# A change to a kernel

A Trainium2 kernel in raw Bass. Each change is traced through the code before it is run; then its result is given, and at the end why.

## The inputs

From the reference program:

~~~python
D_MODEL = 1024
BATCH = 1
SEQ = 1024
DEPTH = 1
DEC_BATCH = 8
DEC_SEQ = 4
PAST_LEN = 2048
PAGE_SIZE = 128
HEAD_DIM = 64
N_HEADS = 8
N_KV_HEADS = 2
GROUP = N_HEADS // N_KV_HEADS
ATTN_WIDTH = N_HEADS * HEAD_DIM
KV_WIDTH = N_KV_HEADS * HEAD_DIM
CMP_BLOCK = 64
CMP_HIDDEN = 128
SEL_BLOCK = CMP_BLOCK
N_SEL = 16
WINDOW = 512
WIN_QBLOCK = 128
SEL_QBLOCK = 64
ROT_DIM = HEAD_DIM // 4
ROPE_THETA = 500000.0
RNN_WIDTH = D_MODEL - ATTN_WIDTH
RNN_BLOCKS = 8
RNN_BLOCK_W = RNN_WIDTH // RNN_BLOCKS
CONV_W = 4
LRU_C = 8.0
D_FF = ((8 * D_MODEL + 3 * 256 - 1) // (3 * 256)) * 256
IN_COLS = 2 * RNN_WIDTH + ATTN_WIDTH + 6 * KV_WIDTH + 3 * N_HEADS
ATTN_SCALE = HEAD_DIM ** -0.5
EPS = 1e-6
NEG_INF = -1e30
FORCE_SCORE = 1e4
kernel_name = 'hymba_rglru_nsa_adaln_step'
~~~

The reference program's inputs, by name, type and shape:

~~~text
x_prompt: float32 [1, 1024, 1024]
x_sample: float32 [8, 4, 1024]
cache_cmp_kv: float32 [1, 160, 128, 2, 2, 64]
cache_sel_kv: float32 [1, 160, 128, 2, 2, 64]
state_win_kv: float32 [1, 8, 512, 2, 2, 64]
state_conv: float32 [1, 8, 3, 512]
state_lru_h: float32 [1, 8, 512]
page_table: int32 [8, 16]
c_prompt: float32 [1, 1024]
c_sample: float32 [8, 1024]
ln1_g: float32 [1, 1024]
ln2_g: float32 [1, 1024]
w_ada: float32 [1, 1024, 6144]
b_ada: float32 [1, 6144]
w_in: float32 [1, 1024, 2328]
conv_w: float32 [1, 4, 512]
conv_b: float32 [1, 512]
lru_wa: float32 [1, 8, 64, 64]
lru_ba: float32 [1, 512]
lru_wx: float32 [1, 8, 64, 64]
lru_bx: float32 [1, 512]
lru_lambda: float32 [1, 512]
cmp_pe: float32 [1, 2, 64, 64]
cmp_w1: float32 [1, 2, 64, 64, 128]
cmp_w2: float32 [1, 2, 128, 64]
gn_rnn: float32 [1, 512]
gn_attn: float32 [1, 512]
w_out: float32 [1, 1024, 1024]
w_gate: float32 [1, 1024, 2816]
w_up: float32 [1, 1024, 2816]
w_down: float32 [1, 2816, 1024]
final_g: float32 [1024]
~~~

## The kernel

This version passes the check below. Parts that the changes do not touch are left out, as marked.

~~~python
import math
from contextlib import ExitStack
import numpy as np
import concourse.bass as bass
from concourse import mybir
F32 = mybir.dt.float32
I32 = mybir.dt.int32
ALU = mybir.AluOpType
ACT = mybir.ActivationFunctionType
AX = mybir.AxisListType.X
ds = bass.ds
P = 128
D_MODEL = 1024
SEQ = 1024
DEC_BATCH = 8
DEC_SEQ = 4
PAST_LEN = 2048
PAGE_SIZE = 128
N_PAGES = PAST_LEN // PAGE_SIZE
HEAD_DIM = 64
N_HEADS = 8
N_KV = 2
GROUP = N_HEADS // N_KV
ATTN_WIDTH = N_HEADS * HEAD_DIM
KV_WIDTH = N_KV * HEAD_DIM
BLOCK = 64
CMP_HIDDEN = 128
N_SEL = 16
WINDOW = 512
ROT_DIM = HEAD_DIM // 4
HALF = ROT_DIM // 2
ROPE_THETA = 500000.0
RNN_WIDTH = D_MODEL - ATTN_WIDTH
RNN_BLOCK_W = RNN_WIDTH // 8
CONV_W = 4
LRU_C = 8.0
D_FF = ((8 * D_MODEL + 3 * 256 - 1) // (3 * 256)) * 256
SCALE = HEAD_DIM ** -0.5
EPS = 1e-6
NEG = -1e30
KD = D_MODEL // P
RS = DEC_BATCH * DEC_SEQ
ROWS = SEQ + RS
TILES = SEQ // P
NG = 3
GR = ROWS // NG
KR = RNN_WIDTH // P
KA = ATTN_WIDTH // P
KF = D_FF // P
COND = 1 + DEC_BATCH
KV_COLS = 6 * KV_WIDTH
NAT_COLS = KV_COLS + 3 * N_HEADS
Q_COL = 2 * RNN_WIDTH
NAT_COL = Q_COL + ATTN_WIDTH
NBP = SEQ // BLOCK
NBS = PAST_LEN // BLOCK
SG = DEC_BATCH // 4
BT = DEC_BATCH // SG
QR = N_KV * DEC_SEQ * GROUP
TP = PAST_LEN // P
WP = WINDOW // P
L_CHUNK = 8
N_LCH = BLOCK // L_CHUNK
ROWF = L_CHUNK * 2 * KV_WIDTH
NFREE = N_SEL - 3
NCAND = NBS - 2
VEC = {}
# ... lines 68 to 73 left out
N_VEC = _at
class Steps:
    def __init__(self, eng, sem):
        self.eng, self.sem, self.base, self.n = eng, sem, 0, 0
    def done(self, ins):
        ins.then_inc(self.sem, 1)
        self.n += 1
    def fence(self):
        self.eng.wait_ge(self.sem, self.base + self.n)
    def then(self, ins):
        self.done(ins)
        self.fence()
    def enter(self, i, per):
        self.start, self.per = self.base + self.n, per
        self.base, self.n = self.start + i * per, 0
    def leave(self, trips):
        assert self.n == self.per, (self.n, self.per)
        self.base, self.n = self.start + trips * self.per, 0
def bcast(ap, axis, n):
    v = ap.unsqueeze(axis)
    shape = list(v.shape)
    shape[axis] = n
    return v.to_broadcast(shape)
def constants():
# ... lines 98 to 101 left out
    pos = np.concatenate([np.arange(SEQ), np.tile(PAST_LEN + np.arange(DEC_SEQ), DEC_BATCH)]).astype(f)
# ... lines 103 to 141 left out
class Ctx:
    def __init__(self, nc, stack, dram):
        self.nc, self.stack, self.dram, self.made = nc, stack, dram, []
        self.psum = stack.enter_context(nc.psum_tensor("banks", [P, 8 * 512], F32))
        self.ps = [self.psum[:, j * 512:(j + 1) * 512] for j in range(8)]
    def sems(self, names):
        made = [self.nc.alloc_semaphore(name=n) for n in names.split()]
        self.made += made
        return made
    def recycle(self):
        self.nc.clear_and_free_semaphores(self.made)
        self.made = []
        self.nc.all_engine_barrier()
def sb(nc, stack, name, shape, dt=F32):
    return stack.enter_context(nc.sbuf_tensor(name, shape, dt))
WC = 4
LATE_WC = 1
EARLY = 2 * KD
def factor_sums(pe, out, w, cT):
    for c in range(KD):
        m = pe.matmul(out, lhsT=cT[:, c, :], rhs=w[:, c, :], start=(c == 0), stop=(c == KD - 1))
    return m
def turn_factors(pe, bank, at, nat, ident, n):
    for m in range(n):
        r = pe.matmul(bank[:, ds(at * COND + m * COND, COND)], lhsT=nat[:, m * P:(m + 1) * P], rhs=ident[0:COND, 0:COND],
                      start=True, stop=True)
    return r
# ... lines 169 to 192 left out
        def _(sp):
            sp.dma_start(ident[:, :], d["ident"]).then_inc(ident_loaded, 16)
            sp.dma_start(c_nat[0:1, :], d["c_prompt"]).then_inc(cond_loaded, 16)
            sp.dma_start(c_nat[1:COND, :], d["c_sample"]).then_inc(cond_loaded, 16)
            for j in range(2):
                sp.dma_start(x_nat[:, 4 * j:4 * j + 4, :],
                             d["x_prompt"][0, 4 * j * P:(4 * j + 4) * P, :].rearrange("(t p) n -> p t n", p=P)
                             ).then_inc(x_loaded[j], 16)
            sp.dma_start(x_nat[0:RS, TILES, :], d["x_sample"].rearrange("b s n -> (b s) n")).then_inc(x_loaded[2], 16)
            for q in range(EARLY // WC):
                sp.dma_start(w[q], w_view[:, :, q * WC * P:(q + 1) * WC * P]).then_inc(w_loaded[q], 16)
# ... lines 204 to 301 left out
def norm_rows(k, tag, parts, sources, outs, adaln=None):
# ... lines 303 to 307 left out
    NPART = len(parts)
# ... lines 309 to 370 left out
def copy_chunk(dst):
    def take(dve, s, i, p, banks, tmp):
        for g in range(NG):
            r = dve.tensor_copy(dst[:, ds(i * 2 + p, 1), g * GR:(g + 1) * GR], banks[g].unsqueeze(1))
            if g < NG - 1:
                s.done(r)
        return r
    take.per = 2 * (NG - 1)
    return take
def rg_lru(k, z_in, z_gate, vec, state, mods, cT, ident):
    nc, ps, d = k.nc, k.ps, k.dram
    SLOTS = KR
# ... lines 383 to 388 left out
    LATE = 6 * KD - EARLY
    ROUNDS = LATE // LATE_WC // SLOTS
    V = {n: vec[:, a:b] for n, (a, b) in VEC.items()}
    LAST = 3 + 3 * DEC_BATCH + 1 + DEC_BATCH
# ... lines 393 to 402 left out
        last = sb(nc, st, "last", [P, KR, LAST])
# ... lines 404 to 426 left out
        def _(pool):
            pool.memset(wa[:, :, :, :], 0.0).then_inc(cleared, 1)
        @block.tensor
        def _(pe):
            def factors(i, p):
                pe.wait_ge(ada_loaded[p], i * 16 + 16)
                pe.wait_ge(ada_copied, i * SLOTS + p + 1)
                factor_sums(pe, ps[6][p % 2 * 32:p % 2 * 32 + COND, 0:LATE_WC * P], w_ada[p], cT).then_inc(ada_summed, 1)
            def turn(i, p):
                pe.wait_ge(ada_copied, i * SLOTS + p + 3)
                turn_factors(pe, ps[7], i * (SLOTS * LATE_WC) + p * LATE_WC, f_nat[:, p, :], ident, LATE_WC).then_inc(ada_turned, 1)
# ... lines 438 to 468 left out
            def take_factors(count):
                for _ in range(count):
                    n = next(blocks)
                    act.wait_ge(ada_summed, SLOTS + n + 1)
                    act.wait_ge(ada_turned, n + 1)
                    act.activation(f_nat[:, n % SLOTS, :], ps[6][n % 2 * 32:n % 2 * 32 + COND, 0:LATE_WC * P], ACT.Copy
                                   ).then_inc(ada_copied, 1)
# ... lines 476 to 566 left out
def keys_and_values(k, hT, qT, qR, kvn, kT, gates, q_plain, q_rot, k_new, v_new, gate_rows, ident, kv_stored):
# ... lines 568 to 572 left out
    HN = NAT_COLS // 2
    T9 = TILES + 1
    with ExitStack() as st:
# ... lines 576 to 583 left out
        def rows_of(t):
            return min(P, ROWS - t * P)
# ... lines 586 to 672 left out
        def _(dve):
# ... lines 674 to 711 left out
            T = [tmp[:, j, :].rearrange("p (t h n) -> p t h n", h=N_KV, n=HALF) for j in range(4)]
# ... lines 713 to 734 left out
def compress(k, ck_s, cv_s, ck_p, cv_p, ident, page_rows, space):
# ... lines 736 to 744 left out
    NPB = NBP + 1
    counts = [P, P, NPB]
    LP = L_CHUNK // 2
    STEPS = (SG + 1) * LP
    TRIPS = N_LCH // 2
    AHEAD = STEPS + 1
# ... lines 751 to 765 left out
        def turn_of(v):
            return v // LP, v % LP
        def source(v, p):
            g, l = turn_of(v)
            n = counts[g]
            buf = (rows[g][p] if g < SG else prows[p][:, :])[0:n, :].rearrange("p (l c n) -> p l c n", c=2, n=KV_WIDTH)
            return buf[:, 2 * l:2 * l + 2], n
        def sums(g, c):
            n = 2 * counts[g]
            return ps[c][:, g * n:(g + 1) * n] if g < SG else ps[2][:, c * n:(c + 1) * n]
# ... lines 776 to 793 left out
        def _(pool):
            pool.memset(zero[:, :], 0.0).then_inc(zero_set, 1)
            pool.memset(w2k[:, :, :], 0.0).then_inc(w2_clear, 1)
            for n in range(N_LCH):
                p = n % 2
                if n >= 2:
                    pool.wait_ge(multiplied, (n - 1) * STEPS + AHEAD)
                for g in range(SG):
                    pool.indirect_dma_start(rows[g][p], None, cmp_rows,
                                            bass.IndirectOffsetOnAxis(ap=page_rows[:, g, n:n + 1], axis=0)
                                            ).then_inc(rows_loaded[g][p], 16)
# ... lines 805 to 864 left out
        def copy_turn(eng, copy, copied, e, i, p, v):
            at = p * STEPS + v
            n = counts[turn_of(v)[0]]
            eng.wait_ge(turned, i * (2 * STEPS) + at + 1)
            eng.wait_ge(multiplied, i * (2 * STEPS) + at - 1 + AHEAD)
            for h in range(N_KV):
                copy(zt[at % 2][e * HEAD_DIM:(e + 1) * HEAD_DIM, :, h * n:(h + 1) * n],
                     ps[4 + 2 * (at % 2) + e][h * HEAD_DIM:(h + 1) * HEAD_DIM, 0:2 * n].rearrange("p (c n) -> p c n", c=2)
                     ).then_inc(copied, 1)
        @block.scalar
        def _(act):
            with act.Fori(0, TRIPS) as i:
                for p in range(2):
                    for v in range(STEPS):
                        copy_turn(act, lambda o, x: act.activation(o, x, ACT.Copy), copied_a, 1, i, p, v)
            act.wait_ge(bias_ready, 1)
            for c in range(2):
                for g in range(SG + 1):
                    dst = hid[:, c, g, :] if g < SG else hid_p[:, c, :]
                    act.activation(dst, sums(g, c), ACT.Gelu_apprx_tanh, bias=bias[:, c:c + 1]
                                   ).then_inc(hid_ready, 1)
# ... lines 886 to 904 left out
def prompt_attention(k, qT, qR, kvn, kT, gates, ck_p, cv_p, attn, ident):
# ... lines 906 to 911 left out
    WT = WINDOW // P
    units = [(t, h, br) for t in range(TILES) for h in range(N_KV) for br in (1, 2)]
    tiles_of = [list(range(t + 1)) if br == 1 else list(range(max(0, t - WT), t + 1)) for t, h, br in units]
    U = len(units)
# ... lines 916 to 918 left out
    HT = TILES // 2
    with ExitStack() as st:
# ... lines 921 to 923 left out
        Q = [sb(nc, st, f"q_rot{h}", [P, SEQ]) for h in range(N_KV)]
        QC = [sb(nc, st, f"q_plain{h}", [P, SEQ]) for h in range(N_KV)]
# ... lines 926 to 937 left out
        def _(sp):
            sp.dma_start(diag[:, :], d["mask_diag"]).then_inc(masks_loaded, 16)
            sp.dma_start(tail[:, :], d["mask_tail"]).then_inc(masks_loaded, 16)
            sp.dma_start(cmask[:, :, :].rearrange("p t n -> p (t n)"), d["mask_cmp"]).then_inc(masks_loaded, 16)
            sp.wait_ge(v_clear, 1)
            for j in range(HT * N_KV):
                sp.dma_start(vx[j * NBP:(j + 1) * NBP, j, :], cv_p[:, (j % N_KV) * HEAD_DIM:(j % N_KV + 1) * HEAD_DIM]
                             ).then_inc(v_spread, 16)
        @block.gpsimd
        def _(pool):
            pool.memset(vx[:, :, :], 0.0).then_inc(v_clear, 1)
# ... lines 949 to 1022 left out
                        turn(u - 2)
                    if u >= 3:
                        pv(u - 3)
        @block.scalar
        def _(act):
            with act.Fori(0, KA) as i:
                def exp(u):
                    act.wait_ge(max_ready, i * U + u + 1)
                    if u >= 2:
                        act.wait_ge(turned0, i * U + u - 1)
                        if second[u - 2]:
                            act.wait_ge(turned1, i * C1 + upto[u - 2])
                    n = len(tiles_of[u]) * P
                    if u >= 4:
                        act.wait_ge(merged, i * U + u - 3)
                    act.activation(probs[u % 2][:, 0:n], psum[:, (u % 2) * 1024:(u % 2) * 1024 + n], ACT.Exp,
                                   bias=nmax[:, u % 4:u % 4 + 1], accum_out=den[:, u % 4:u % 4 + 1]).then_inc(probs_ready, 1)
                def copy(u):
                    act.wait_ge(turned0, i * U + u + 1)
                    if u >= 2:
                        act.wait_ge(out_summed, i * U + u - 1)
                    n = min(len(tiles_of[u]), 4) * P
                    act.activation(pT[u % 2][:, 0:n], ps[4][:, 0:n], ACT.Copy).then_inc(copied0, 1)
                act.wait_ge(cmp_shifted, i + 1)
                act.activation(cs[:, :, :, :], cs[:, :, :, :], ACT.Exp).then_inc(cmp_exp, 1)
                for u in range(U + 2):
                    if u < U:
                        exp(u)
                    if u >= 2:
                        copy(u - 2)
        @block.vector
        def _(dve):
            s = Steps(dve, stepped)
            for h in range(N_KV):
                other = slice((1 - h) * HEAD_DIM, (2 - h) * HEAD_DIM)
                s.done(dve.memset(Q[h][other, :], 0.0))
                s.done(dve.memset(QC[h][other, :], 0.0))
            s.fence()
            dve.wait_ge(masks_loaded, 48)
            for dst, src in ((diag_b, diag), (tail_b, tail), (ident_b, ident)):
                dve.tensor_copy(dst[:, :], src[:, :]).then_inc(masks_cast, 1)
            per = 2 + 7 + 2 * U
            with dve.Fori(0, KA) as i:
                s.enter(i, per)
                def top(u):
                    dve.wait_ge(scored, i * U + u + 1)
                    if u >= 4:
                        dve.wait_ge(probs_ready, i * U + u - 3)
                    n = len(tiles_of[u]) * P
                    dve.tensor_reduce(nmax[:, u % 4:u % 4 + 1], psum[:, (u % 2) * 1024:(u % 2) * 1024 + n], AX, ALU.max,
                                      negate=True).then_inc(max_ready, 1)
                def copy(u):
                    if second[u]:
                        dve.wait_ge(turned1, i * C1 + upto[u])
                        if u >= 2:
                            dve.wait_ge(out_summed, i * U + u - 1)
                        n = len(tiles_of[u]) * P
                        dve.tensor_copy(pT[u % 2][:, 512:n], ps[5][:, 0:n - 512]).then_inc(copied1, 1)
                def merge(u):
                    t, h, br = units[u]
                    j = slice(u % 4, u % 4 + 1)
                    dve.wait_ge(probs_ready, i * U + u + 1)
                    s.then(dve.reciprocal(coef[:, j], den[:, j]))
                    s.then(dve.tensor_tensor(coef[:, j], coef[:, j], gsel[:, t, br, h:h + 1], ALU.mult))
                    dve.wait_ge(out_summed, i * U + u + 1)
                    out = attn[:, t, ds(i * HEAD_DIM + h * GROUP * HEAD_DIM, HEAD_DIM)]
                    if u:
                        dve.wait_ge(merged, i * U + u)
                    dve.scalar_tensor_tensor(out, ps[6 + u % 2][:, 0:HEAD_DIM], coef[:, j], out, ALU.mult, ALU.add
                                             ).then_inc(merged, 1)
                for h in range(N_KV):
                    part = slice(h * HEAD_DIM, (h + 1) * HEAD_DIM)
                    for dst, src in ((Q, qR), (QC, qT)):
                        dve.tensor_scalar(dst[h][part, :], src[part, ds(i, 1), 0:SEQ].rearrange("p a n -> p (a n)"), SCALE,
                                          None, ALU.mult).then_inc(staged, 1)
                for h in range(N_KV):
                    s.done(dve.tensor_copy(gsel[:, :, :, h], gates[:, 0:TILES, :].rearrange("p t (b h) -> p t b h", b=3)[
                        :, :, :, ds(i + h * GROUP, 1)].rearrange("p t b h -> p t (b h)")))
                dve.wait_ge(cmp_scored, i + 1)
                scores = ps[6][:, 0:TILES * N_KV * NBP].rearrange("p (t h n) -> p t h n", h=N_KV, n=NBP)
                s.then(dve.tensor_tensor(cs[:, :, :, :], scores, bcast(cmask[:, :, :], 2, N_KV), ALU.add))
                s.then(dve.tensor_reduce(cst[:, 0, :, :], cs[:, :, :, :], AX, ALU.max))
                s.then(dve.tensor_scalar(cst[:, 0, :, :], cst[:, 0, :, :], -1e29, None, ALU.max))
                dve.tensor_tensor(cs[:, :, :, :], cs[:, :, :, :], bcast(cst[:, 0, :, :], 3, NBP), ALU.subtract
                                  ).then_inc(cmp_shifted, 1)
                dve.wait_ge(cmp_exp, i + 1)
                s.then(dve.tensor_reduce(cst[:, 1, :, :], cs[:, :, :, :], AX, ALU.add))
                s.then(dve.tensor_scalar(cst[:, 1, :, :], cst[:, 1, :, :], 1e-30, None, ALU.max))
                s.then(dve.reciprocal(cst[:, 1, :, :], cst[:, 1, :, :]))
                s.then(dve.tensor_tensor(cst[:, 1, :, :], cst[:, 1, :, :], gsel[:, :, 0, :], ALU.mult))
                dve.tensor_tensor(cs[:, :, :, :], cs[:, :, :, :], bcast(cst[:, 1, :, :], 3, NBP), ALU.mult
                                  ).then_inc(cmp_probs, 1)
                top(0)
                top(1)
                dve.wait_ge(cmp_turned, i + 1)
                dve.tensor_copy(cT[:, :, :], ps[7][:, 0:2 * P].rearrange("p (a n) -> p a n", a=2)).then_inc(cmp_copied, 1)
                for j in range(2):
                    dve.wait_ge(cmp_summed, i * 2 + j + 1)
                    for h in range(N_KV):
                        r = dve.tensor_copy(attn[:, j * HT:(j + 1) * HT, ds(i * HEAD_DIM + h * GROUP * HEAD_DIM, HEAD_DIM)],
                                            ps[6 + j][:, :].rearrange("p (t h n) -> p t h n", h=N_KV, n=HEAD_DIM)[:, :, h, :])
                        r.then_inc(cmp_merged if h else merged_half, 1)
                dve.wait_ge(cmp_merged, i * 2 + 2)
                dve.wait_ge(merged_half, i * 2 + 2)
                for u in range(2, U + 3):
                    if u < U:
                        top(u)
                    if u < U + 2:
                        copy(u - 2)
                    if u >= 3:
                        merge(u - 3)
                s.leave(KA)
            dve.wait_ge(merged, KA * U)
def sample_attention(k, q_plain, q_rot, k_new, v_new, gate_rows, ck_s, cv_s, page_parts, attn, ident, space, win_space,
                     score_space):
    nc, ps, d = k.nc, k.ps, k.dram
    (masks_loaded, kv_loaded, win_loaded, consts_set, misc_summed, misc_taken, k_turned, k_copied_v, k_copied_a, k_used,
     chunk_taken, exp_ready, exp_done, cmp_norm, probs_scaled, p_turned, p_copied_v, p_copied_a, p_used, kv_used, opened, out_done,
     out_taken, out_stored, out_back, stepped) = k.sems(" ".join("s7_" + n for n in (
         "masks_loaded kv_loaded win_loaded consts_set misc_summed misc_taken k_turned k_copied_v k_copied_a k_used "
         "chunk_taken exp_ready exp_done cmp_norm probs_scaled p_turned p_copied_v p_copied_a p_used kv_used opened out_done "
         "out_taken out_stored out_back stepped").split()))
    NS, NW = PAST_LEN + RS, WINDOW + RS
    CH = 5
    UN = CH * BT
    TURNS = [("cmp", 0, 0, False), ("win", 0, 4, False), ("win", 4, 1, True)] + [
        ("sel", 4 * j, 4, False) for j in range(4)] + [("sel", 16, 1, True)]
    NT = len(TURNS)
    SLOTTED = [0, 1, 2, NT - 1]
    NU = len(SLOTTED)
    MISC = 4
    runs = d["cache_sel_kv"][0].rearrange("a (r t) c h d -> (a r) (t c h d)", t=TP)
    with ExitStack() as st:
        kv = sb(nc, st, "past_kv", [P, BT, TP, 2 * KV_WIDTH])
        wkv = win_space[:, 0:BT * WP * 2 * KV_WIDTH].rearrange("p (b t n) -> p b t n", b=BT, t=WP)
        kTs = [sb(nc, st, f"kTs{j}", [P, 512]) for j in range(4)]
        sel, win = score_space[:, 0:NS], score_space[:, NS:NS + NW]
        cmp_ = sb(nc, st, "cmp_scores", [P, NBS])
        cmp_g = sb(nc, st, "cmp_gated", [P, NBS])
        pT = [score_space[:, NS + NW + j * 4 * P:NS + NW + (j + 1) * 4 * P].rearrange("p (t n) -> p t n", t=4)
              for j in range(2)]
        zero = sb(nc, st, "s_zero", [P, QR])
        mask_new = sb(nc, st, "mask_new", [P, SG, RS])
        at = NS + NW + 2 * 4 * P
        mask_win = score_space[:, at:at + WP * P]
        square = NCAND * NCAND
        earlier = space[:, 0:square].rearrange("p (a b) -> p a b", a=NCAND)
        ranks = space[:, square:3 * square].rearrange("p (x a b) -> p x a b", x=2, a=NCAND)
        same = space[:, 3 * square:3 * square + P]
        out = space[0:QR, 3 * square + P:3 * square + P + 512]
        imp = sb(nc, st, "importance", [P, NBS])
        rank = sb(nc, st, "rank", [P, NCAND])
        unselected = sb(nc, st, "unselected", [P, NBS])
        stat = sb(nc, st, "s_stat", [P, 3, 3])
        block = st.enter_context(nc.Block())
        rows_of = {"cmp": cmp_g, "win": win, "sel": sel}
        def unit(w):
            return w // BT, w % BT
        def copied(eng, count_v, count_a, n, base):
            eng.wait_ge(count_a if n % 2 else count_v, base + n // 2 + 1)
        @block.sync
        def _(sp):
            for dst, name in ((mask_new[:, :, :].rearrange("p g n -> p (g n)"), "mask_new"), (mask_win[:, :], "mask_win"),
                              (same, "same_query"), (space[:, 0:square], "earlier")):
                sp.dma_start(dst, d[name]).then_inc(masks_loaded, 16)
            for g in range(SG):
                if g:
                    sp.wait_ge(p_used, NU * (g - 1) + 3)
                for b in range(BT):
                    sp.dma_start(wkv[:, b, :, :], d["state_win_kv"][0, g * BT + b].rearrange("(p t) c h d -> p t (c h d)", p=P)
                                 ).then_inc(win_loaded, 16)
                sp.wait_ge(out_taken, g + 1)
                sp.dma_start(d["attn_scratch"][g].rearrange("r b n -> r (b n)"), out).then_inc(out_stored, 16)
                sp.wait_ge(out_stored, 16 * (g + 1))
                for b in range(BT):
                    for h in range(N_KV):
                        src = d["attn_scratch"][g, h * DEC_SEQ * GROUP:(h + 1) * DEC_SEQ * GROUP, b,
                                                h * HEAD_DIM:(h + 1) * HEAD_DIM].rearrange("(s q) n -> s q n", q=GROUP)
                        row = (g * BT + b) * DEC_SEQ
                        sp.dma_start(attn[row:row + DEC_SEQ, TILES, h * GROUP * HEAD_DIM:(h + 1) * GROUP * HEAD_DIM].rearrange(
                            "s (q n) -> s q n", q=GROUP), src).then_inc(out_back, 16)
            sp.wait_ge(out_back, 16 * SG * BT * N_KV)
        @block.gpsimd
        def _(pool):
            pool.memset(zero[:, :], 0.0).then_inc(consts_set, 1)
            for g in range(SG):
                for b in range(BT):
                    n = g * BT + b
                    if g:
                        pool.wait_ge(kv_used, n - BT + 1)
                    pool.indirect_dma_start(kv[:, b, :, :].rearrange("p t n -> p (t n)"), None, runs,
                                            bass.IndirectOffsetOnAxis(ap=page_parts[:, n:n + 1], axis=0)).then_inc(kv_loaded, 16)
            pool.wait_ge(kv_loaded, 16 * DEC_BATCH)
        @block.tensor
        def _(pe):
            pe.wait_ge(consts_set, 1)
            pe.wait_ge(masks_loaded, 64)
            for g in range(SG):
                def misc(m, product):
                    if g * MISC + m:
                        pe.wait_ge(misc_taken, g * MISC + m)
                    product().then_inc(misc_summed, 1)
                def over_samples(rhs_of, lhs, cols):
                    def product():
                        for b in range(BT):
                            r = pe.matmul(ps[7][:, 0:cols], lhsT=lhs[:, g * BT + b, :], rhs=rhs_of(b), start=(b == 0),
                                          stop=(b == BT - 1))
                        return r
                    return product
                def turn_k(w):
                    c, b = unit(w)
                    n = g * UN + w
                    if n >= 2:
                        copied(pe, k_copied_v, k_copied_a, n - 2, 0)
                    if w == 0:
                        pe.wait_ge(win_loaded, 16 * BT * (g + 1))
                    if w == BT:
                        pe.wait_ge(kv_loaded, 16 * BT * (g + 1))
                    src = wkv if c == 0 else kv
                    for j in range(4):
                        m = pe.transpose(ps[2 + n % 2][:, j * P:(j + 1) * P], src[:, b, (max(c - 1, 0) * 4 + j), 0:KV_WIDTH],
                                         ident[:, :])
                    m.then_inc(k_turned, 1)
                def score(w):
                    c, b = unit(w)
                    n = g * UN + w
                    at = g * CH + c
                    copied(pe, k_copied_v, k_copied_a, n, 0)
                    if b == 0 and at >= 2:
                        pe.wait_ge(chunk_taken, at - 1)
                    pe.matmul(ps[at % 2][:, :], lhsT=q_rot[:, g * BT + b, :], rhs=kTs[n % 4][:, :], start=(b == 0),
                              stop=(b == BT - 1)).then_inc(k_used, 1)
                def turn_p(j):
                    br, tile, count, new = TURNS[j]
                    n = g * NT + j
                    if n >= 2:
                        copied(pe, p_copied_v, p_copied_a, n - 2, 0)
                    if br == "cmp":
                        m = pe.transpose(ps[4 + n % 2][0:NBS, 0:P], cmp_g[:, :], ident[:, :])
                    elif new:
                        m = pe.transpose(ps[4 + n % 2][0:RS, 0:P], rows_of[br][:, tile * P:tile * P + RS], ident[:, :])
                    else:
                        for i in range(count):
                            m = pe.transpose(ps[4 + n % 2][:, i * P:(i + 1) * P], rows_of[br][:, (tile + i) * P:(tile + i + 1) * P],
                                             ident[:, :])
                    m.then_inc(p_turned, 1)
                def pv(j):
                    br, tile, count, new = TURNS[j]
                    n = g * NT + j
                    copied(pe, p_copied_v, p_copied_a, n, 0)
                    for i in range(max(count, 1)):
                        for b in range(BT):
                            col = slice(b * QR, (b + 1) * QR)
                            if br == "cmp":
                                lhs, rhs = pT[n % 2][0:NBS, 0, col], cv_s[:, g * BT + b, :]
                            elif new:
                                lhs, rhs = pT[n % 2][0:RS, 0, col], v_new[:, 0 if br == "sel" else 1, :]
                            else:
                                lhs, rhs = pT[n % 2][:, i, col], wkv[:, b, tile + i, KV_WIDTH:2 * KV_WIDTH]
                            m = pe.matmul(ps[6][0:QR, b * P:(b + 1) * P], lhsT=lhs, rhs=rhs, start=False, stop=False,
                                          skip_group_check=True)
                    m.then_inc(p_used, 1)
                def pv_past(b):
                    for i in range(TP):
                        m = pe.matmul(ps[6][0:QR, b * P:(b + 1) * P], lhsT=sel[:, i * P + b * QR:i * P + (b + 1) * QR],
                                      rhs=kv[:, b, i, KV_WIDTH:2 * KV_WIDTH], start=False, stop=False, skip_group_check=True)
                    m.then_inc(kv_used, 1)
                def units(a, b):
                    turn_k(a)
                    for w in range(a, b):
                        if w + 1 < b:
                            turn_k(w + 1)
                        score(w)
                if g:
                    pe.wait_ge(out_taken, g)
                pe.matmul(ps[6][0:QR, :], lhsT=zero[:, :], rhs=mask_win[:, :], start=True, stop=False, skip_group_check=True
                          ).then_inc(opened, 1)
                misc(0, over_samples(lambda b: ck_s[:, (g * BT + b) * NBS:(g * BT + b + 1) * NBS], q_plain, NBS))
                units(0, BT)
                misc(1, over_samples(lambda b: k_new[:, 1, :], q_rot, RS))
                pe.wait_ge(cmp_norm, g + 1)
                misc(2, lambda: pe.matmul(ps[7][:, 0:NBS], lhsT=same, rhs=cmp_[:, :], start=True, stop=True))
                pe.wait_ge(probs_scaled, 3 * g + 1)
                turn_p(0)
                units(BT, UN)
                misc(3, over_samples(lambda b: k_new[:, 0, :], q_rot, RS))
                pv(0)
                pe.wait_ge(probs_scaled, 3 * g + 2)
                turn_p(1)
                turn_p(2)
                pv(1)
                pv(2)
                pe.wait_ge(probs_scaled, 3 * g + 3)
                turn_p(3)
                for j in range(4, NT):
                    turn_p(j)
                pv(NT - 1)
                copied(pe, p_copied_v, p_copied_a, g * NT + NT - 2, 0)
                for b in range(BT):
                    pv_past(b)
                pe.matmul(ps[6][0:QR, :], lhsT=zero[:, :], rhs=mask_win[:, :], start=False, stop=True, skip_group_check=True
                          ).then_inc(out_done, 1)
        def copy_k(eng, copy, count, g, w):
            n = g * UN + w
            eng.wait_ge(k_turned, n + 1)
            if n >= 4:
                eng.wait_ge(k_used, n - 3)
            copy(kTs[n % 4][:, :], ps[2 + n % 2]).then_inc(count, 1)
        def copy_p(eng, copy, count, g, j):
            n = g * NT + j
            br, tile, c, new = TURNS[j]
            eng.wait_ge(p_turned, n + 1)
            if j in SLOTTED and g * NU + SLOTTED.index(j) >= 2:
                eng.wait_ge(p_used, g * NU + SLOTTED.index(j) - 1)
            if j not in SLOTTED:
                copy(sel[:, tile * P:(tile + c) * P], ps[4 + n % 2]).then_inc(count, 1)
            elif br == "cmp" or new:
                copy(pT[n % 2][0:RS, 0, :], ps[4 + n % 2][0:RS, 0:P]).then_inc(count, 1)
            else:
                copy(pT[n % 2][:, :, :], ps[4 + n % 2].rearrange("p (a n) -> p a n", a=4)).then_inc(count, 1)
        @block.scalar
        def _(act):
            def copy(o, x):
                return act.activation(o, x, ACT.Copy)
            for g in range(SG):
                def exp(j, rows):
                    act.wait_ge(exp_ready, 3 * g + j + 1)
                    act.activation(rows, rows, ACT.Exp, bias=stat[:, j, 0:1], scale=SCALE, accum_out=stat[:, j, 1:2]
                                   ).then_inc(exp_done, 1)
                exp(0, cmp_[:, :])
                for w in (1, 3):
                    copy_k(act, copy, k_copied_a, g, w)
                exp(1, win[:, :])
                for w in range(BT + 1, UN, 2):
                    copy_k(act, copy, k_copied_a, g, w)
                exp(2, sel[:, :])
                for j in range(NT):
                    if j % 2:
                        copy_p(act, copy, p_copied_a, g, j)
        @block.vector
        def _(dve):
            s = Steps(dve, stepped)
            dve.wait_ge(masks_loaded, 64)
            for g in range(SG):
                def take_misc(m, op):
                    dve.wait_ge(misc_summed, g * MISC + m + 1)
                    op().then_inc(misc_taken, 1)
                    dve.wait_ge(misc_taken, g * MISC + m + 1)
                def top(j, rows):
                    s.then(dve.tensor_reduce(stat[:, j, 0:1], rows, AX, ALU.max))
                    dve.tensor_scalar(stat[:, j, 0:1], stat[:, j, 0:1], -SCALE, None, ALU.mult).then_inc(exp_ready, 1)
                def weight(j, gate, rows, dst):
                    s.then(dve.reciprocal(stat[:, j, 2:3], stat[:, j, 1:2]))
                    if j == 0:
                        dve.tensor_scalar(cmp_[:, :], cmp_[:, :], stat[:, j, 2:3], None, ALU.mult).then_inc(cmp_norm, 1)
                        dve.wait_ge(cmp_norm, g + 1)
                        dve.tensor_scalar(dst, rows, gate_rows[:, g, gate:gate + 1], None, ALU.mult).then_inc(probs_scaled, 1)
                    else:
                        s.then(dve.tensor_tensor(stat[:, j, 2:3], stat[:, j, 2:3], gate_rows[:, g, gate:gate + 1], ALU.mult))
                        dve.tensor_scalar(dst, rows, stat[:, j, 2:3], None, ALU.mult).then_inc(probs_scaled, 1)
                def take_chunk(c):
                    at = g * CH + c
                    dve.wait_ge(k_used, g * UN + BT * (c + 1))
                    bank = ps[at % 2]
                    if c == 0:
                        dve.tensor_tensor(win[:, 0:WINDOW], bank, mask_win[:, :], ALU.add).then_inc(chunk_taken, 1)
                    else:
                        lay = "p (t k r) -> p t k r"
                        dve.tensor_tensor(sel[:, (c - 1) * 512:c * 512].rearrange(lay, t=4, r=4), bank.rearrange(lay, t=4, r=4),
                                          bcast(bcast(unselected[:, :], 1, 4), 3, 4), ALU.add).then_inc(chunk_taken, 1)
                if g:
                    dve.wait_ge(p_turned, NT * g)
                take_misc(0, lambda: dve.tensor_copy(cmp_[:, :], ps[7][:, 0:NBS]))
                top(0, cmp_[:, :])
                dve.wait_ge(exp_done, 3 * g + 1)
                weight(0, 0, cmp_[:, :], cmp_g[:, :])
                for w in (0, 2):
                    copy_k(dve, dve.tensor_copy, k_copied_v, g, w)
                take_chunk(0)
                take_misc(1, lambda: dve.tensor_tensor(win[:, WINDOW:NW], ps[7][:, 0:RS], mask_new[:, g, :], ALU.add))
                dve.wait_ge(chunk_taken, g * CH + 1)
                top(1, win[:, :])
                take_misc(2, lambda: dve.tensor_copy(imp[:, :], ps[7][:, 0:NBS]))
                cand = imp[:, 1:1 + NCAND]
                a, b = bcast(cand, 1, NCAND), bcast(cand, 2, NCAND)
                s.done(dve.tensor_tensor(ranks[:, 0, :, :], a, b, ALU.is_gt))
                s.then(dve.tensor_tensor(ranks[:, 1, :, :], a, b, ALU.is_equal))
                s.then(dve.tensor_tensor(ranks[:, 1, :, :], ranks[:, 1, :, :], earlier[:, :, :], ALU.mult))
                s.then(dve.tensor_tensor(ranks[:, 0, :, :], ranks[:, 0, :, :], ranks[:, 1, :, :], ALU.add))
                s.done(dve.memset(unselected[:, :], 0.0))
                s.then(dve.tensor_reduce(rank[:, :], ranks[:, 0, :, :], AX, ALU.add))
                s.then(dve.tensor_scalar(unselected[:, 1:1 + NCAND], rank[:, :], float(NFREE), NEG, ALU.is_ge, ALU.mult))
                if g:
                    dve.wait_ge(kv_used, BT * g)
                for w in range(BT, UN):
                    if w % 2 == 0:
                        copy_k(dve, dve.tensor_copy, k_copied_v, g, w)
                    if w % BT == BT - 1:
                        take_chunk(w // BT)
                take_misc(3, lambda: dve.tensor_tensor(sel[:, PAST_LEN:NS], ps[7][:, 0:RS], mask_new[:, g, :], ALU.add))
                dve.wait_ge(exp_done, 3 * g + 2)
                weight(1, 2, win[:, :], win[:, :])
                dve.wait_ge(chunk_taken, (g + 1) * CH)
                top(2, sel[:, :])
                dve.wait_ge(exp_done, 3 * g + 3)
                weight(2, 1, sel[:, :], sel[:, :])
                for j in range(0, NT, 2):
                    copy_p(dve, dve.tensor_copy, p_copied_v, g, j)
                dve.wait_ge(out_done, g + 1)
                dve.tensor_copy(out, ps[6][0:QR, :]).then_inc(out_taken, 1)
def turn_attention(k, attn, merged, ident):
    nc, ps = k.nc, k.ps
    turned, copied_v, copied_a = k.sems("s8_turned s8_copied_v s8_copied_a")
    with nc.Block() as block:
        @block.tensor
        def _(pe):
            for t in range(TILES + 1):
                n = min(P, ROWS - t * P)
                if t >= 4:
                    pe.wait_ge(copied_a if t % 2 else copied_v, (t - 4) // 2 + 1)
                for c in range(KA):
                    m = pe.transpose(ps[t % 4][:, c * P:c * P + n], attn[0:n, t, c * P:(c + 1) * P], ident[0:n, 0:n])
                m.then_inc(turned, 1)
        def copy(eng, op, count, odd):
            for t in range(odd, TILES + 1, 2):
                n = min(P, ROWS - t * P)
                eng.wait_ge(turned, t + 1)
                op(merged[:, KR:KR + KA, t * P:t * P + n], ps[t % 4].rearrange("p (c n) -> p c n", c=KA)[:, :, 0:n]
                   ).then_inc(count, 1)
        @block.vector
        def _(dve):
            copy(dve, dve.tensor_copy, copied_v, 0)
        @block.scalar
        def _(act):
            copy(act, lambda o, x: act.activation(o, x, ACT.Copy), copied_a, 1)
def add_gated(xT, gate):
    def take(dve, s, i, p, banks, tmp):
        for g in range(NG):
            (a, b), rest = prompt_split(g)
            o = xT[:, ds(i * 2 + p, 1), a:b].rearrange("p a n -> p (a n)")
            s.done(dve.scalar_tensor_tensor(o, banks[g][:, 0:b - a], gate[:, ds(i * 2 + p, 1), 0:1].rearrange("p a n -> p (a n)"),
                                            o, ALU.mult, ALU.add))
            if rest:
                r0 = rest[0] - g * GR
                s.then(dve.tensor_tensor(tmp.rearrange("p (b s) -> p b s", s=DEC_SEQ),
                                         banks[g][:, r0:GR].rearrange("p (b s) -> p b s", s=DEC_SEQ),
                                         bcast(gate[:, ds(i * 2 + p, 1), 1:COND].rearrange("p a n -> p (a n)"), 2, DEC_SEQ),
                                         ALU.mult))
                o = xT[:, ds(i * 2 + p, 1), rest[0]:rest[1]].rearrange("p a n -> p (a n)")
                r = dve.tensor_tensor(o, o, tmp, ALU.add)
        return r
    take.n_loads, take.per = 1, 2 * (NG + 1)
    return take
def ffn_up(k, hT, hidden, space):
    nc, ps, d = k.nc, k.ps, k.dram
    loaded0, loaded1, used0, used1, gate_summed, summed, silu_done, taken = k.sems(
        "s11_loaded0 s11_loaded1 s11_used0 s11_used1 s11_gate_summed s11_summed s11_silu_done s11_taken")
    loaded, used = [loaded0, loaded1], [used0, used1]
    TRIPS = KF // 2
    BODY = 2 * NG
    views = [d[n][0].rearrange("(k p) n -> p k n", p=P) for n in ("w_gate", "w_up")]
    with ExitStack() as st:
        w = [[sb(nc, st, f"w_ff{j}_{p}", [P, KD, P]) for j in range(2)] for p in range(2)]
        act_g = [space[:, g, 0:GR] for g in range(NG)]
        block = st.enter_context(nc.Block())
        @block.sync
        def _(sp):
            with sp.Fori(0, TRIPS) as i:
                for p in range(2):
                    sp.wait_ge(used[p], i + 1)
                    for j in range(2):
                        sp.dma_start(w[p][j][:, :, :], views[j][:, :, ds(i * (2 * P) + p * P, P)]).then_inc(loaded[p], 16)
        @block.tensor
        def _(pe):
            pe.sem_inc(used[0], 1)
            pe.sem_inc(used[1], 1)
            with pe.Fori(0, TRIPS) as i:
                for p in range(2):
                    pe.wait_ge(loaded[p], i * 32 + 32)
                    for g in range(NG):
                        pe.wait_ge(taken, i * BODY + p * NG + g + 1)
                        for j in range(2):
                            for c in range(KD):
                                m = pe.matmul(ps[2 * g + j][:, 0:GR], lhsT=w[p][j][:, c, :], rhs=hT[:, c, g * GR:(g + 1) * GR],
                                              start=(c == 0), stop=(c == KD - 1))
                            if not j:
                                m.then_inc(gate_summed, 1)
                            elif g < NG - 1:
                                m.then_inc(summed, 1)
                    m.then_inc(used[p], 1)
        @block.scalar
        def _(act):
            with act.Fori(0, TRIPS) as i:
                for p in range(2):
                    for g in range(NG):
                        n = p * NG + g
                        act.wait_ge(gate_summed, i * BODY + n + 1)
                        act.wait_ge(taken, i * BODY + n + 1)
                        act.activation(act_g[g], ps[2 * g][:, 0:GR], ACT.Silu).then_inc(silu_done, 1)
        @block.vector
        def _(dve):
            dve.sem_inc(taken, NG)
            with dve.Fori(0, TRIPS) as i:
                for p in range(2):
                    for g in range(NG):
                        n = p * NG + g
                        dve.wait_ge(silu_done, i * BODY + n + 1)
                        if g < NG - 1:
                            dve.wait_ge(summed, i * (2 * (NG - 1)) + p * (NG - 1) + g + 1)
                        else:
                            dve.wait_ge(used[p], i + 2)
                        dve.tensor_tensor(hidden[:, ds(i * 2 + p, 1), g * GR:(g + 1) * GR], act_g[g].unsqueeze(1),
                                          ps[2 * g + 1][:, 0:GR].unsqueeze(1), ALU.mult).then_inc(taken, 1)
            dve.wait_ge(taken, NG + TRIPS * BODY)
def store_rows(k, yT, ident, win_copied):
    nc, ps, d = k.nc, k.ps, k.dram
    turned, copied_v, copied_a, *rows_stored = k.sems("s14_turned s14_copied_v s14_copied_a s14_stored0 s14_stored1 s14_stored2 s14_stored3")
    with ExitStack() as st:
        y = [sb(nc, st, f"y{j}", [P, D_MODEL]) for j in range(4)]
        block = st.enter_context(nc.Block())
        @block.tensor
        def _(pe):
            for t in range(TILES + 1):
                n = min(P, ROWS - t * P)
                for h in range(2):
                    step = 2 * t + h
                    if step >= 8:
                        pe.wait_ge(copied_a if h else copied_v, (step - 8) // 2 + 1)
                    for c in range(4):
                        m = pe.transpose(ps[step % 8][0:n, c * P:(c + 1) * P], yT[:, 4 * h + c, t * P:t * P + n], ident[:, :])
                    m.then_inc(turned, 1)
        def copy(eng, op, count, h):
            for t in range(TILES + 1):
                n = min(P, ROWS - t * P)
                eng.wait_ge(turned, 2 * t + h + 1)
                if t >= 4:
                    eng.wait_ge(rows_stored[t % 4], 16 * (t // 4))
                op(y[t % 4][0:n, h * 512:(h + 1) * 512], ps[(2 * t + h) % 8][0:n, :]).then_inc(count, 1)
        @block.vector
        def _(dve):
            copy(dve, dve.tensor_copy, copied_v, 0)
        @block.scalar
        def _(act):
            copy(act, lambda o, x: act.activation(o, x, ACT.Copy), copied_a, 1)
        @block.sync
        def _(sp):
            for t in range(TILES + 1):
                n = min(P, ROWS - t * P)
                sp.wait_ge(copied_v, t + 1)
                sp.wait_ge(copied_a, t + 1)
                dst = d["y_prompt"][0, t * P:(t + 1) * P, :] if t < TILES else d["y_sample"].rearrange("b s n -> (b s) n")
                sp.dma_start(dst, y[t % 4][0:n, :]).then_inc(rows_stored[t % 4], 16)
            for j in range(4):
                sp.wait_ge(rows_stored[j], 16 * ((TILES - j) // 4 + 1))
            sp.wait_ge(win_copied, 16)
F32R = mybir.dt.float32r
def split_hi(act, hi, raw):
    return act.activation(hi, raw, ACT.Copy)
def split_lo(dve, lo, raw, hi):
    return dve.tensor_tensor(lo, raw, hi.bitcast(F32), ALU.subtract)
def three_passes(pe, out, w_hi, w_lo, x_hi, x_lo, first, last):
    pe.matmul(out, lhsT=w_hi, rhs=x_hi, start=first, stop=False)
    pe.matmul(out, lhsT=w_hi, rhs=x_lo, start=False, stop=False)
    return pe.matmul(out, lhsT=w_lo, rhs=x_hi, start=False, stop=last)
def project_split(k, tag, KC, H, loads, x_hi, x_lo, source, groups, take, space=None):
    nc, ps = k.nc, k.ps
    KB, NGR = KC // H, len(groups)
    trips, n_dma = sum(n for n, _, _ in loads), loads[0][1]
    names = "loaded0 loaded1 hi_done lo_done used x_hi_done x_lo_done taken0 taken1 stepped"
    loaded0, loaded1, hi_done, lo_done, used, x_hi_done, x_lo_done, taken0, taken1, stepped = k.sems(
        " ".join(f"{tag}_{n}" for n in names.split()))
    loaded, taken = [loaded0, loaded1], [taken0, taken1]
    BODY = 2 * H
    with ExitStack() as st:
        if space is None:
# ... lines 1598 to 1604 left out
        def _(sp):
            start = 0
            for n_trips, _, load in loads:
                with sp.Fori(0, n_trips) as i:
                    for n in range(BODY):
                        sp.wait_ge(lo_done, i * BODY + start * BODY + n + 1)
                        for x in load(sp, i, n // H, n % H, raw[n % 2]):
                            x.then_inc(loaded[n % 2], 16)
                start += n_trips
# ... lines 1614 to 1632 left out
            def hi(i, n):
                act.wait_ge(loaded[n % 2], (i * H + n // 2) * (16 * n_dma) + 16 * n_dma)
                act.wait_ge(used, i * BODY + n + 1)
                split_hi(act, w_hi[n % 2][:, :, :], raw[n % 2]).then_inc(hi_done, 1)
# ... lines 1637 to 1648 left out
            def lo(i, n):
                dve.wait_ge(hi_done, i * BODY + n + 1)
                split_lo(dve, w_lo[n % 2][:, :, :], raw[n % 2], w_hi[n % 2][:, :, :]).then_inc(lo_done, 1)
            def trip(i, last):
                s.enter(i, take.per) if not last else None
                for n in range(BODY):
                    if not (last and n == BODY - 1):
                        lo(i + (n + 1) // BODY, (n + 1) % BODY)
                    if n % H == H - 1:
                        p = n // H
                        dve.wait_ge(used, i * BODY + n + 3)
                        take(dve, s, i, p, [ps[NGR * p + j][:, 0:b - a] for j, (a, b) in enumerate(groups)], tmp[:, p, :]
                             ).then_inc(taken[p], 1)
                s.leave(trips - 1) if not last else None
# ... lines 1663 to 1695 left out
def ffn(k, hT, xT, gate):
# ... lines 1697 to 1702 left out
    UP, HALVES = KF, 2
    HB = KF // HALVES
    DOWN = KD * HALVES
    BLOCKS = UP + DOWN
# ... lines 1707 to 1767 left out
        def rows_of(g):
            return slice(g * GR, (g + 1) * GR)
        @block.scalar
        def _(act):
            def hi(i, per, b, n):
                s = b % 2
                act.wait_ge(loaded[s], i * (per // 2 * 32) + b // 2 * 32 + 32)
                act.wait_ge(used, i * per + b + 1)
                split_hi(act, w_hi[s][:, 0:n, :], raw[s][:, 0:n, :]).then_inc(hi_done, 1)
            def split_rows(g):
                for c in range(KD):
                    split_hi(act, h_hi[:, c, :], hT[:, c, rows_of(g)]).then_inc(h_hi_done, 1)
            def up_trip(i, g, last):
                b0, u0 = g * BLOCKS, g * UP
                for p in range(2):
                    hi(i, 2, b0 + p + 1, HB if last and p else 2 * KD)
                    act.wait_ge(gate_summed, i * 2 + u0 + p + 1)
                    act.wait_ge(hid_lo_done, i * 2 + u0 + p + 1)
                    act.activation(silu[p][:, :], ps[2 * p][:, 0:GR], ACT.Silu).then_inc(silu_done, 1)
                    act.wait_ge(mixed, i * 2 + u0 + p + 3)
                    split_hi(act, hid_hi[:, ds(i * 2 + p, 1), :], silu[p][:, :].unsqueeze(1)).then_inc(hid_hi_done, 1)
            def down_trip(i, g, last):
                b0 = g * BLOCKS + UP
                for n in range(2 * HALVES):
                    end = last and n == 2 * HALVES - 1
                    if not (end and g == NG - 1):
                        hi(i, 2 * HALVES, b0 + n + 1, 2 * KD if end else HB)
# ... lines 1795 to 1811 left out
            def lo(i, per, b, n):
                q = b % 2
                dve.wait_ge(hi_done, i * per + b + 1)
                split_lo(dve, w_lo[q][:, 0:n, :], raw[q][:, 0:n, :], w_hi[q][:, 0:n, :]).then_inc(lo_done, 1)
            def split_rows(g):
                for c in range(KD):
                    dve.wait_ge(h_hi_done, g * KD + c + 1)
                    split_lo(dve, h_lo[:, c, :], hT[:, c, rows_of(g)], h_hi[:, c, :]).then_inc(h_lo_done, 1)
            def up_trip(i, g, last):
                b0, u0 = g * BLOCKS, g * UP
                for p in range(2):
                    lo(i, 2, b0 + p + 1, HB if last and p else 2 * KD)
                    dve.wait_ge(silu_done, i * 2 + u0 + p + 1)
                    dve.wait_ge(used, i * 2 + b0 + p + 3)
                    dve.tensor_tensor(silu[p][:, :], silu[p][:, :], ps[2 * p + 1][:, 0:GR], ALU.mult).then_inc(mixed, 1)
                    dve.wait_ge(hid_hi_done, i * 2 + u0 + p + 1)
                    split_lo(dve, hid_lo[:, ds(i * 2 + p, 1), :], silu[p][:, :].unsqueeze(1), hid_hi[:, ds(i * 2 + p, 1), :]
                             ).then_inc(hid_lo_done, 1)
            def down_trip(i, g, last, take):
                b0 = g * BLOCKS + UP
                for n in range(2 * HALVES):
                    end = last and n == 2 * HALVES - 1
                    if not (end and g == NG - 1):
                        lo(i, 2 * HALVES, b0 + n + 1, 2 * KD if end else HB)
                    if n % HALVES == HALVES - 1:
                        p = n // HALVES
                        dve.wait_ge(used, i * (2 * HALVES) + b0 + n + 3)
                        take(dve, s, i, p, [ps[4 + p][:, 0:GR]], tmp[:, p, :]).then_inc(taken, 1)
# ... lines 1840 to 1856 left out
def hymba_step(nc, dram):
    with ExitStack() as outer:
# ... lines 1859 to 1869 left out
        dram["gate_scratch"] = nc.dram_tensor("gate_scratch", (N_KV, RS, 3 * GROUP), F32, kind="Internal").ap()
        dram["attn_scratch"] = nc.dram_tensor("attn_scratch", (SG, QR, BT, KV_WIDTH), F32, kind="Internal").ap()
        V = {n: vec[:, a:b] for n, (a, b) in VEC.items()}
        def factor(j):
            return mods[:, j * KD:(j + 1) * KD, :]
        w_in = dram["w_in"][0].rearrange("(k p) n -> p k n", p=P)
        hT = sb(nc, outer, "hT", [P, KD, ROWS])
# ... lines 1877 to 1895 left out
        KB = KD // 2
        def load_z(sp, i, p, h, w):
            at = i * (2 * P) + p * P
            return [sp.dma_start(w[:, q * KB // 2:(q + 1) * KB // 2, :],
                                 w_in[:, h * KB + q * KB // 2:h * KB + (q + 1) * KB // 2, ds(at, P)]) for q in range(2)]
        def load_q(sp, i, p, h, w):
            at = i * (2 * HEAD_DIM) + Q_COL + p * HEAD_DIM
            return [sp.dma_start(w[:, :, q * HEAD_DIM:(q + 1) * HEAD_DIM],
                                 w_in[:, h * KB:(h + 1) * KB, ds(at + q * GROUP * HEAD_DIM, HEAD_DIM)]) for q in range(2)]
# ... lines 1905 to 1948 left out
_INS = ['x_prompt', 'x_sample', 'cache_cmp_kv', 'cache_sel_kv', 'state_win_kv', 'state_conv', 'state_lru_h',
# ... lines 1950 to 1952 left out
_OUTS = [("y_prompt", (1, SEQ, D_MODEL)), ("y_sample", (DEC_BATCH, DEC_SEQ, D_MODEL)),
# ... lines 1954 to 1958 left out
def kernel(**inputs):
# ... lines 1960 to 1965 left out
    for name, a in laid.items():
        arrays[f"in_{name}"] = a
        dram[name] = nc.dram_tensor(f"in_{name}", a.shape, mybir.dt.from_np(a.dtype), kind="ExternalInput").ap()
    for name, shape in _OUTS:
        dram[name] = nc.dram_tensor(f"out_{name}", shape, F32, kind="ExternalOutput").ap()
# ... lines 1971 to 1974 left out
~~~

## The check

Each version is built for the chip and then run in the instruction-level simulator with its race detector on. The run must end, and the outputs must be finite and agree with the reference within bounds. A version can fail by a data race, a semaphore race, a deadlock, NaN or inf, wrong values, a read of memory that it has not written, or a refusal by the build. The simulator fills memory that was never written with NaN and refuses most reads of bytes that still belong to an earlier tile.

## Change 1, to the kernel above

~~~diff
--- before.py
+++ after.py
@@ -1185,12 +1185,16 @@
             for dst, name in ((mask_new[:, :, :].rearrange("p g n -> p (g n)"), "mask_new"), (mask_win[:, :], "mask_win"),
                               (same, "same_query"), (space[:, 0:square], "earlier")):
                 sp.dma_start(dst, d[name]).then_inc(masks_loaded, 16)
-            for g in range(SG):
+            def load_window(g):
                 if g:
                     sp.wait_ge(p_used, NU * (g - 1) + 3)
                 for b in range(BT):
                     sp.dma_start(wkv[:, b, :, :], d["state_win_kv"][0, g * BT + b].rearrange("(p t) c h d -> p t (c h d)", p=P)
                                  ).then_inc(win_loaded, 16)
+            load_window(0)
+            for g in range(SG):
+                if g + 1 < SG:
+                    load_window(g + 1)
                 sp.wait_ge(out_taken, g + 1)
                 sp.dma_start(d["attn_scratch"][g].rearrange("r b n -> r (b n)"), out).then_inc(out_stored, 16)
                 sp.wait_ge(out_stored, 16 * (g + 1))
@@ -1429,6 +1433,8 @@
                 for j in range(0, NT, 2):
                     copy_p(dve, dve.tensor_copy, p_copied_v, g, j)
                 dve.wait_ge(out_done, g + 1)
+                if g:
+                    dve.wait_ge(out_stored, 16 * g)
                 dve.tensor_copy(out, ps[6][0:QR, :]).then_inc(out_taken, 1)
 def turn_attention(k, attn, merged, ident):
     nc, ps = k.nc, k.ps
~~~

### Trace

1. The hunks.
   - Hunk 1 (SP stream of `sample_attention`): the window load becomes `load_window(g)`. It is called for 0 before the loop, then for `g + 1` at the head of trip `g`, ahead of `sp.wait_ge(out_taken, g + 1)`. It touches `wkv`, `win_loaded` and `p_used`.
   - Hunk 2 (Vector stream): for `g` = 1, `dve.wait_ge(out_stored, 16 * g)` is inserted before the copy of `ps[6]` into `out`.

2. Constants: SG = 2, BT = 4, NU = 4, NT = 8, SLOTTED = [0, 1, 2, 7]. The new SP order is: four loads for g=0; wait `p_used` >= 4*0+3 = 3; four loads for g=1; wait `out_taken` >= 1; store 0; wait `out_stored` >= 16; eight return DMAs. Trip 1 makes no load (2 < 2 is false), waits `out_taken` >= 2, makes store 1, waits 32, makes eight return DMAs, and the final wait is 16*2*4*2 = 256. The DMA counts are 8 window loads, 2 stores and 16 returns, as before.

3. Does the early g=1 load overwrite `wkv` while g=0 still reads it? The readers are `turn_k(0..3)`, where `src = wkv if c == 0`, and `pv(1)`, the only win turn with `new` False (`wkv[:, b, tile + i, KV_WIDTH:...]`). PE order is units(0,4), ..., pv(0), pv(1), pv(2), with `m.then_inc(p_used, 1)` after each. Value 3 is reached by the last matmul of `pv(2)`. The Trainium skill's TensorE page says that matmuls start and complete in program order, so every `wkv` read has finished by then. What follows in g=0 is `turn_p(3)` to `turn_p(7)`, which read `sel`, `pv(7)`, which reads `v_new`, `pv_past`, which reads `sel` and `kv`, and the closing matmul, which reads `zero` and `mask_win`. Closed by `sp.wait_ge(p_used, NU * (g - 1) + 3)`.

4. Can g=1 increments of `win_loaded` meet the g=0 wait? PE waits 64 at w=0, g=0, and 128 at w=0, g=1. The g=1 loads start only after `p_used` = 3, which PE produces after passing 64. The first 64 therefore come from the four g=0 loads alone, and 128 requires all eight complete. This also orders the g=1 writes after the g=0 writes of `wkv`. Closed.

5. Can the hoisted wait block SP? `p_used` = 3 needs only g=0 work on PE, Vector and Scalar, GpSimd's memset of `zero`, and the loads. In g=0, Vector reaches `out_taken` = 1 without any store, because `if g:` skips the new wait. PE reaches pv(2) before `out_done`, and needs `probs_scaled` 2, with no SP event beyond masks and g=0 windows. No cycle.

6. What did the old placement order implicitly? Formerly the g=1 loads followed `sp.wait_ge(out_stored, 16)`, so PE's g=1 work, `out_done` 2 and the second write of `out` came after store 0 had read `out`. That chain is now gone: `win_loaded` 128 no longer implies the store. Does the second copy race with store 0? Vector now waits `out_stored` >= 16 just before `dve.tensor_copy(out, ps[6][0:QR, :])`. The DMA page states that the full 16 means that all data has landed, so the reads of `out` are over. The added wait closes it.

7. Is that new wait met by one set of increments only? Store 1 comes after `out_taken` 2, which Vector produces after the wait. Only store 0 can bring 16. SP's wait for 16 is likewise before store 1. For deadlock: store 0 needs `out_taken` 1 and nothing from Vector's g=1 trip. Closed.

8. Did other g=1 accesses lean on the old chain?
   - PE's opening of `ps[6]` has its own `out_taken` wait.
   - `cmp_`, `win` and `cmp_g` are guarded by `p_turned` 8, `sel` by `kv_used` 4, `kTs` by `k_used`, and `pT` by `p_used`: at g=1, j=0 waits 3 and j=1 waits 4.
   - `ranks` occupies `space` columns square to 3*square, while `out` begins at 3*square + P, so Vector's rank writes miss an outstanding store.
   - Return DMAs read `attn_scratch[0]`, while store 1 writes `attn_scratch[1]`. Their `attn` rows are 0–15 and 16–31 of tile TILES, and no compute engine in this function touches them.

9. Could the g=1 load hit another tensor in `win_space`? The backing allocation is in the omitted part of `hymba_step`. Within this function only `wkv` is cut from it, at the same 4*4*256 = 4096 columns as for g=0. A live g=0 tile there would already be overwritten by `load_window(0)`.

10. Legality: the new operand is only a semaphore wait on Vector, and `out_stored` is unpacked in the enclosing scope. The DMA shapes and issuing queue are unchanged, and nothing is allocated. The end of the block still waits for all returns, and both stores are awaited by SP.

11. The riskiest new access is Vector's second write of `out` against store 0's read, freed by the hoist and closed by `dve.wait_ge(out_stored, 16 * g)`. The next is the early overwrite of `wkv`, closed by `p_used` >= 3. No fault was found in the printed lines. The forecast is that the version passes.

Verdict before the run: it passes the check (chance of passing: 96 in 100).

### Result

The version passed the check.

## Why change 1 passed

A near version failed with a data race:

~~~text
RaceCondition: Single-core race (core 0)
WRITE(hT) without proper synchronization with prior op READ(hT) that updates s7_out_stored to 16, but this WRITE only waited on s7_out_stored >= 0 since its last clear or decrement (8 increments before that are not counted). The prior op is SDMA packets on HWDGE queue of SP (qSPDynamicHW) engines 0,1,2,3,4,5,6,7,8,9,10,11,12,13,14,15 (#182 on engine 0).
[cut]
~~~

From that version to this one:

~~~diff
--- before.py
+++ after.py
@@ -1434,4 +1434,6 @@
                     copy_p(dve, dve.tensor_copy, p_copied_v, g, j)
                 dve.wait_ge(out_done, g + 1)
+                if g:
+                    dve.wait_ge(out_stored, 16 * g)
                 dve.tensor_copy(out, ps[6][0:QR, :]).then_inc(out_taken, 1)
 def turn_attention(k, attn, merged, ident):
~~~

The weak point is the second write of `out`. `out` is a view of `space`, and store 0 reads it by DMA. Before the change, SP passed `sp.wait_ge(out_stored, 16 * (g + 1))` for g=0 and only then issued the g=1 window loads. PE's `win_loaded` wait of 128, and so `out_done` 2 and Vector's second copy, could not come before store 0 had completed.

Hoisting `load_window(g + 1)` above the store cuts that chain. The new line `dve.wait_ge(out_stored, 16 * g)`, under `if g:`, restores the order directly: Vector writes `out` at g=1 only after the 16 increments of store 0.

The near version lacks just those two lines. Its message reports a WRITE against a prior READ whose DMA on SP's queue updates `s7_out_stored` to 16, with the write having waited only for 0. This fits store 0 and the second `dve.tensor_copy(out, ps[6][0:QR, :])`. The message names the memory `hT`; that `space` is carved from `hT` is likely, since the lines that pass it in are left out.

The early overwrite of `wkv` is held by `p_used` >= 3, which comes after `pv(2)`. The deciding rule comes from the message and the code; the DMA page adds that only the full 16 means the transfer is complete.

On a chip. No chip run of this version is shown, and a pass in the simulator leaves that open.

The trace in hindsight. The forecast was right. Step 6 decided it: it found the lost chain from store 0 through `win_loaded` to the second copy, and closed it with the added wait. The near version's message confirms that pair. Step 7 recounts correctly, since only store 0 can bring 16. Steps 3 and 4 also hold on recount: `p_used` 3 follows `pv(2)`, and `win_loaded` is 64 and then 128. The pass settles, for the simulator only, the deadlock doubts of steps 5 and 7 and the overlap doubt of step 9. Step 9 rested in part on left-out lines, as it said. One phrase of step 6 is too wide: in the old order not all of PE's g=1 work came after store 0, since the opening matmul of `ps[6]` and `misc(0)` come before the `win_loaded` wait of 128. The chain to `out_done` 2 and the second copy is as the step says.

To carry over. When a DMA load is hoisted above a store and its completion wait, list what the old order protected through the load's semaphore, here the reuse of the store's source buffer, and check that the writer of that buffer still comes after the store's full count of 16, by its own wait as here or through a chain of other engines' waits as before the change.
